# A change to a kernel

A Trainium2 kernel in raw Bass. Each change is traced through the code before it is run; then its result is given, and at the end why.

## The inputs

From the reference program:

~~~python
D_MODEL = 1024
BATCH = 1
SEQ = 512
DEPTH = 2
N_HEADS = 16
HEAD_DIM = D_MODEL // N_HEADS
D_FF = -(-8 * D_MODEL // (3 * 256)) * 256
N_A_LAYERS = DEPTH // 2
N_B_LAYERS = DEPTH - N_A_LAYERS
BLOCK = 128
ROPE_THETA = 10000.0
NORM_EPS = 1e-6
DILATED_BRANCHES = ((128, 1), (512, 4), (2048, 16))
DEPTH_2 = 1
CHUNK = 64
D_SHORT = D_MODEL
D_CONF = D_MODEL
SHORT_K = 3
CONF_K = 31
D_FF_2 = -(-8 * D_MODEL // (3 * 256)) * 256
N_MOD = 6
EPS = 1e-6
LN_EPS = 1e-5
SPLITS = (D_SHORT, 2 * D_SHORT, 3 * D_SHORT,
          3 * D_SHORT + D_CONF, 3 * D_SHORT + 2 * D_CONF,
          3 * D_SHORT + 2 * D_CONF + D_MODEL)
D_IN = 3 * D_SHORT + 2 * D_CONF + 2 * D_MODEL
_drawn_inputs = setup_inputs
def setup_inputs(seed=0):
    out = dict(first_inputs(seed))
    for name, value in second_inputs(seed + 1).items():
        if name != "x":
            out[name + "_2"] = value
    return out
def setup_inputs(seed=0):
    import zlib
    import numpy as np
    out = dict(_drawn_inputs(seed))
    spreads = {}
    factors = {'norm_mix': 3.285,
     'norm_kv': 8.0,
     'norm_ffn': 2.92,
     'norm_final': 2.728,
     'norm_mix_g_2': 3.016,
     'conv_conf_b_2': 27.103,
     'conf_ln_g_2': 51.937,
     'conf_ln_b_2': 183.037,
     'norm_ffn_g_2': 3.701}
    for name, (base, spread) in spreads.items():
        noise = np.random.default_rng([zlib.crc32(name.encode()), seed]).standard_normal(out[name].shape)
        drawn = base * np.exp(spread * noise) if base else spread * noise
        out[name] = __import__('jax').numpy.asarray(drawn.astype(out[name].dtype))
    for name, factor in factors.items():
        out[name] = (out[name] * factor).astype(out[name].dtype)
    return out
~~~

## The kernel

This version passes the check below. Parts that the changes do not touch are left out, as marked.

~~~python
from contextlib import ExitStack
import numpy as np
import concourse.bass as bass
from concourse import mybir
F32 = mybir.dt.float32
F32R = mybir.dt.float32r
BF16 = mybir.dt.bfloat16
ALU = mybir.AluOpType
ACT = mybir.ActivationFunctionType
P = 128
SEQ = 512
D = 1024
KD = D // P
# ... lines 14 to 21 left out
EPS = 1e-6
# ... lines 23 to 44 left out
V_MIX0, V_MIX1, V_KV, V_FFN0, V_FFN1, V_FIN, V_MIX2, V_CB, V_LG, V_LB, V_FFN2, V_FIN2, V_C, V_ADA = (
# ... lines 46 to 78 left out
def loop(eng, lo, hi, body, peel=False):
# ... lines 80 to 84 left out
def build_program(nc, x_t, const_d, vec_d, stream, ada_w, c_row, out_t):
    with ExitStack() as ctx:
        def sb(name, shape, dt=F32, stack=ctx):
            return stack.enter_context(nc.sbuf_tensor(name, shape, dt))
        def sem(name):
            return ctx.enter_context(nc.semaphore(name))
        h = sb("h", [P, KD, SEQ])
        xh, xl = sb("xh", [P, KD, SEQ], F32R), sb("xl", [P, KD, SEQ], F32R)
        yh, yl = sb("yh", [P, KD, SEQ], F32R), sb("yl", [P, KD, SEQ], F32R)
# ... lines 94 to 99 left out
        rstd = sb("rstd", [P, SEQ])
        ssum = sb("ssum", [P, SEQ])
# ... lines 102 to 120 left out
        x2h, x2l = sb("x2h", [P, KD, SEQ], F32R), sb("x2l", [P, KD, SEQ], F32R)
        with ExitStack() as r:
            qh, ql, kh, kl = [sb(n, [P, SEQ], F32R, r) for n in ("qh", "ql", "kh", "kl")]
# ... lines 124 to 133 left out
        csb, sgt = sb("csb", [P, SEQ]), sb("sgt", [P, SEQ])
        cv = sb("cv", [P, PADS + SEQ])
        G = [ctx.enter_context(nc.psum_tensor(f"G{s}", [P, SEQ], F32)) for s in range(2)]
        Z = [ctx.enter_context(nc.psum_tensor(f"Z{s}", [P, SEQ], F32)) for s in range(BANKS)]
        O = ctx.enter_context(nc.psum_tensor("O", [P, SEQ], F32))
# ... lines 139 to 143 left out
        evac = [sem("evac0"), sem("evac1")]
# ... lines 145 to 147 left out
        sq_ready, sq_added = sem("sq_ready"), sem("sq_added")
# ... lines 149 to 152 left out
        rstd_ready = sem("rstd_ready")
        wide, wide_rstd, wide_ln = sem("wide"), sem("wide_rstd"), sem("wide_ln")
# ... lines 155 to 162 left out
        x2_hi, x2_lo = sem("x2_hi"), sem("x2_lo")
        z_done = sem("z_done")
        stay_ready, take_ready = sem("stay_ready"), sem("take_ready")
        left, taken = sem("left"), sem("taken")
        pv_done = sem("pv_done")
        qk_hi, qk_lo = sem("qk_hi"), sem("qk_lo")
        v_tr, v_nat = sem("v_tr"), sem("v_nat")
        tables, swapped = sem("tables"), sem("swapped")
        o_hi, o_lo = sem("o_hi"), sem("o_lo")
        zmax, zneg, p_exp, rden = sem("zmax"), sem("zneg"), sem("p_exp"), sem("rden")
        half_bank = sem("half_bank")
        p_norm, p_tr = sem("p_norm"), sem("p_tr")
        p_cp_a, p_cp_d = sem("p_cp_a"), sem("p_cp_d")
        silu, a_raw, a_hi, a_lo = sem("silu"), sem("a_raw"), sem("a_hi"), sem("a_lo")
        ada_land = [sem(f"ada_land{s}") for s in range(ROWS)]
# ... lines 178 to 194 left out
            return buf[:, n, :] if isinstance(n, int) else buf[:, bass.ds(n, 1), :].rearrange("p a s -> p (a s)")
        def col(buf, n):
            return buf[:, n:n + 1] if isinstance(n, int) else buf[:, bass.ds(n, 1)]
        ident = con[:, C_ID:C_ID + P]
# ... lines 199 to 207 stand in the diff
        FIRST = (U_CONF, U_FFN[2])
        POOL_OUT = 3
        LAST_FILL = ({0: 0, 2: 1, 10: 8, 13: 10, 15: 11, 24: 14}, {0: 0, 4: 3, 12: 8, 15: 10, 17: 11, 24: 14})
        WF = Z[3]
        FIRST_V = Z[3]
# ... lines 213 to 276 left out
        def _(eng):
# ... lines 278 to 287 left out
            def square(n, s, count, src, ready, value):
                wait_apart(eng, ready, value, passed)
                if not isinstance(count, int) or count > 1:
                    wait_apart(eng, sq_added, count - 1, passed)
                eng.activation(sq[s][:, :], tile(src, n), ACT.Square).then_inc(sq_ready, 1)
            def residual(u0, rnd, gains=None, gains2=None, fin=False, last=False, pairs=KD // 2):
                def pair(u):
                    for s in range(2):
                        n = 2 * (u - u0) + s
                        split_hi(u + 1, s)
                        wait_apart(eng, evac[s], u + 1, passed)
                        if gains is not None:
                            eng.activation(tile(xh, n), tile(h, n), ACT.Copy,
                                           scale=col(vec, gains + n)).then_inc(x_hi, 1)
                        if gains2 is not None:
                            eng.activation(tile(x2h, n), tile(h, n), ACT.Copy,
                                           scale=col(vec, gains2 + n)).then_inc(x2_hi, 1)
                        if fin:
                            wait_apart(eng, sq2_added, n + 1, passed)
                            eng.activation(tmp[s][:, :], tile(h, n), ACT.Square,
                                           scale=col(gfe, n)).then_inc(sq2_ready, 1)
                        square(n, s, 8 * rnd + n, h, evac[s], u + 1)
                        if last:
                            eng.activation(tile(acc, n), tile(h, n), ACT.Copy,
                                           scale=col(vec, V_FIN2 + n)).then_inc(hg_ready, 1)
                with eng.Fori(u0, u0 + pairs) as u:
                    pair(u)
            def half_square(u, joint, rnd, s, half, second=False):
# ... lines 316 to 324 left out
                eng.wait_ge(sq_added, KD * rnd + n - 1)
# ... lines 326 to 330 left out
            def inverse_root(idx, rdx, total, out, eps, between, cols=slice(0, SEQ)):
                eng.wait_ge(wide, idx + 1)
                eng.activation(between[:, cols], total[:, cols], ACT.Ln, bias=epsc[:, eps:eps + 1],
                               scale=1.0 / D).then_inc(wide_ln, 1)
                eng.wait_ge(wide_ln, rdx + 1)
                eng.activation(out[:, cols], between[:, cols], ACT.Exp, scale=-0.5).then_inc(wide_rstd, 1)
            def attention(layer):
                base = PAIRS * layer
                def slot(i, par, gemm=True, attn=True):
                    p = 2 * i + par
                    a, gp = p - 1, p + base
                    def step(j):
                        g = 3 * par + j
                        return U_QKV[layer] + 3 * i + g // 2, g % 2
                    def split(j):
                        if gemm:
                            u, s = step(j)
                            split_hi(u + 1, s)
# ... lines 349 to 353 left out
                    def exp_b(hh):
                        eng.wait_ge(zneg, 2 * a + hh + 1)
                        for b in range(NB):
                            c, o = query_strip(hh, b)
                            w = BLK * (b + 1)
                            at = 16 * hh + b
                            eng.activation(ez[:, c, o:o + w], sp[:, c, o:o + w], ACT.Exp, bias=small[:, at + 4:at + 5],
                                           accum_out=small[:, at + 8:at + 9]).then_inc(p_exp, 1)
                    def copy_turned(c, turn):
                        eng.wait_ge(p_tr, BANKS * (gp - 1) + turn)
                        eng.activation(sp[:, c, :], Z[c][:, :], ACT.Copy).then_inc(p_cp_a, 1)
                    def copy_hi(dst, j):
                        if layer == 0:
                            u, s = step(j)
                            eng.wait_ge(evac[s], u + 1)
                        else:
                            eng.wait_ge(swapped, 64 * (2 * p + j + 1))
                        eng.activation(dst[:, :], qkv[j][:, :], ACT.Copy).then_inc(qk_hi, 1)
                    def values():
                        eng.wait_ge(v_tr, gp)
                        eng.activation(vn[:, :, :].rearrange("p b d -> p (b d)"), O[:, :], ACT.Copy).then_inc(v_nat, 1)
                    def out_hi():
                        wait_apart(eng, pv_done, gp, passed)
                        eng.activation(tile(yh, a), O[:, :], ACT.Copy).then_inc(o_hi, 1)
                    if layer == 0:
                        if attn:
                            sticks_a((0, 1, 2))
                            values()
                            sticks_a((3, 4))
                        split(0)
                        if attn:
                            copy_turned(1, 1)
                        else:
                            eng.wait_ge(gfe_sum, 2)
                            inverse_root(W_IN, R_IN, O, rstd, 0, csb)
                            eng.preload_act_table_set("sigmoid_and_others")
                        if gemm:
                            copy_hi(qh, 0)
                        if attn:
                            copy_turned(2, 3)
                            copy_turned(4, 5)
                        split(1)
                        if gemm:
                            copy_hi(kh, 1)
# ... lines 398 to 418 stand in the diff
                slot(0, 0, attn=False)
                with eng.Fori(0, PAIRS // 2 - 1) as i:
                    slot(i, 1)
                    slot(i + 1, 0)
                slot(PAIRS // 2 - 1, 1)
                slot(PAIRS // 2, 0, gemm=False)
# ... lines 425 to 427 left out
            def ffn(which, hid, last):
                u, f = U_FFN[which], FT * which
                for part, nt in enumerate(PARTS):
                    def unit(n, split=True):
                        v = n + u
                        if split:
# ... lines 434 to 440 left out
                        else:
                            eng.wait_ge(used, 2 * v + 1)
                            eng.wait_ge(evac[1], v)
                            eng.activation(sgt[:, :], G[0][:, :], ACT.Silu).then_inc(evac[0], 1)
                            if split:
                                split_hi(v + 1, 1)
                            wait_apart(eng, evac[1], v + 1, passed)
                            eng.activation(tile(hid, n), csb[:, :], ACT.Copy).then_inc(a_hi, 1)
# ... lines 449 to 453 left out
                    elif which < 2 and part < 2:
# ... lines 455 to 484 left out
            eng.preload_act_table_set("natural_log_exp_and_others")
# ... lines 486 to 493 left out
            for n in range(KD):
                eng.activation(first_sq[n], h[:, n, :], ACT.Square).then_inc(sq_ready, 1)
            attention(0)
# ... lines 497 to 504 stand in the diff
                eng.preload_act_table_set("natural_log_exp_and_others")
                eng.wait_ge(gfe_ready, 1)
                residual(u, Q_FIN, fin=True, pairs=KD // 2 - 1)
            ffn(1, yh, last_of_first)
# ... lines 509 to 517 left out
            inverse_root(W_MIXA, R_MIXA, O, rstd, 1, csb, HALVES[0])
# ... lines 519 to 522 left out
            inverse_root(W_MIXB, R_MIXB, O, rstd, 1, csb, HALVES[1])
# ... lines 524 to 526 left out
            inverse_root(W_FINB, R_FIN, Z[4], WF, 0, csb)
            def gate_conf(u):
                eng.wait_ge(used, 2 * u + 1)
                eng.wait_ge(evac[1], u)
                eng.activation(sgt[:, :], G[0][:, :], ACT.Sigmoid).then_inc(evac[0], 1)
# ... lines 532 to 536 left out
            with eng.Fori(0, KD // 2) as i:
                for par in range(2):
                    def step(j):
                        g = 3 * par + j
                        return U_SHORT + 3 * i + g // 2, g % 2
                    u, s = step(0)
# ... lines 543 to 546 left out
                    eng.activation(csb[:, :], G[s][:, :], ACT.Copy).then_inc(evac[s], 1)
# ... lines 548 to 551 left out
                    eng.activation(tile(yh, 2 * i + par), sq[0][:, :], ACT.Copy).then_inc(s_hi, 1)
            with eng.Fori(U_GA, U_GA + KD) as u:
# ... lines 554 to 556 left out
                eng.activation(sgt[:, :], G[0][:, :], ACT.Sigmoid).then_inc(evac[0], 1)
# ... lines 558 to 560 left out
            def keep_b(n):
# ... lines 562 to 564 left out
                eng.activation(sgb[:, n, :], G[s][:, :], ACT.Copy).then_inc(evac[s], 1)
# ... lines 566 to 568 left out
            def ln_hi(n):
# ... lines 570 to 573 left out
                eng.activation(yh[:, n, :], acc[:, n, :], ACT.Copy).then_inc(u_hi, 1)
# ... lines 575 to 626 left out
        def _(eng):
# ... lines 628 to 652 left out
            def operand_lo(hi, lo, n, gain, hi_sem, lo_sem, count):
# ... lines 654 to 656 left out
            def residual(u0, gate=None, x_before=None, x2_before=None, gains=None, gains2=None, pairs=KD // 2):
                def pair(u):
                    for s in range(2):
                        n = 2 * (u - u0) + s
                        eng.wait_ge(used, 2 * u + s + 1)
                        if gate is None:
                            eng.tensor_tensor(tile(h, n), G[s][:, :], tile(h, n), ALU.add).then_inc(evac[s], 1)
                        else:
                            eng.scalar_tensor_tensor(tile(h, n), G[s][:, :], col(modc, gate + n), tile(h, n),
                                                     ALU.mult, ALU.add).then_inc(evac[s], 1)
                        split_lo(u + 1, s)
                        if gains is not None:
                            eng.wait_ge(evac[s], u + 1)
                            operand_lo(xh, xl, n, col(vec, gains + n), x_hi, x_lo, x_before + n)
                        if gains2 is not None:
                            operand_lo(x2h, x2l, n, col(vec, gains2 + n), x2_hi, x2_lo, x2_before + n)
                with eng.Fori(u0, u0 + pairs) as u:
                    pair(u)
            def statistic(idx, eps, between=None):
                r = idx - (idx > S_MEAN)
                eng.wait_ge(stat, idx + 1)
                eng.tensor_scalar(var4[:, :], O[:, 0:NB], 1.0 / D, eps, ALU.mult, ALU.add).then_inc(var_ready, 1)
                eng.wait_ge(root_ready, r + 1)
                eng.tensor_tensor(tmp[0][:, :].rearrange("p (b t) -> p b t", b=NB),
                                  ident.unsqueeze(1).to_broadcast([P, NB, P]),
                                  root4[:, :].unsqueeze(2).to_broadcast([P, NB, P]), ALU.mult).then_inc(diag_ready, 1)
                if between is not None:
                    split_lo(*between)
                eng.wait_ge(spread, r + 1)
                eng.tensor_copy(rstd[:, :], O[:, :]).then_inc(rstd_ready, 1)
            def attention(layer):
                base = PAIRS * layer
                def slot(i, par, gemm=True, attn=True):
                    p = 2 * i + par
                    a, gp = p - 1, p + base
                    def step(j):
                        g = 3 * par + j
                        return U_QKV[layer] + 3 * i + g // 2, g % 2
                    def split_step(j):
                        u, s = step(j)
                        split_lo(u + 1, s)
                    def project(j, split=True):
                        u, s = step(j)
                        eng.wait_ge(used, 2 * u + s + 1)
                        if j < 2:
                            wait(eng, qk_lo, 2 * gp)
                        else:
                            wait(eng, v_tr, gp)
                        if layer == 1 and j < 2:
                            scale = (HD ** -0.5, 1.0)[j]
                            for dst, at in ((qkv[j], C_COS), (tmp[j], C_SIN)):
                                mm = eng.scalar_tensor_tensor(dst[:, :], G[s][:, :], scale, con[:, at:at + SEQ], ALU.mult,
                                                              ALU.mult)
                            mm.then_inc(evac[s], 1)
                        elif j == 0:
# ... lines 712 to 718 stand in the diff
                    def leave_a(c):
                        eng.wait_ge(stay_ready, BANKS * a + c + 1)
                        for o, w in ((0, 384), (384, 128)) if c < 2 else ((0, 256), (256, 256)) if c == 2 else ((0, SEQ),):
                            part = stay[:, c, o:o + w][:, ::-1]
                            eng.tensor_tensor_scan(part, part, ones[:, 0:1].to_broadcast([P, w]), 1.0, ALU.mult,
# ... lines 724 to 729 left out
                    def maxima_b(hh):
                        n = 2 * a + hh
                        for b in range(NB):
# ... lines 733 to 735 left out
                            eng.tensor_tensor_reduce(sp[:, c, o:o + w], Z[c][:, o:o + w], con[:, at:at + w], 1.0, -3e38,
                                                     ALU.add, ALU.max, small[:, 16 * hh + b:16 * hh + b + 1])\
# ... lines 738 to 752 left out
                    def copy_turned(c, turn):
                        eng.wait_ge(p_tr, BANKS * (gp - 1) + turn)
                        eng.tensor_copy(sp[:, c, :], Z[c][:, :]).then_inc(p_cp_d, 1)
                    def out_lo():
                        eng.wait_ge(o_hi, gp)
                        eng.tensor_tensor(tile(yl, a), O[:, :], f32(tile(yh, a)), ALU.subtract).then_inc(o_lo, 1)
                    if layer == 0:
# ... lines 760 to 770 left out
                        if not attn:
                            split_step(0)
                            eng.wait_ge(wide_rstd, W_IN + 1)
# ... lines 774 to 810 left out
            def ffn(which, last):
                u, f = U_FFN[which], FT * which
                for part, nt in enumerate(PARTS):
                    def hidden(v, split=True):
                        n = v - u
                        if which < 2:
                            eng.wait_ge(used, 2 * v + 1)
                            wait(eng, silu, n + f)
                            eng.tensor_tensor(gs[:, :], G[0][:, :], rstd[:, :], ALU.mult).then_inc(evac[0], 1)
# ... lines 820 to 823 left out
                            eng.tensor_tensor(us[:, :], G[1][:, :], rstd[:, :], ALU.mult).then_inc(evac[1], 1)
                            split_lo(v + 1, 1)
                        else:
# ... lines 827 to 831 left out
                            eng.tensor_tensor(csb[:, :], G[1][:, :], sgt[:, :], ALU.mult).then_inc(evac[1], 1)
# ... lines 833 to 844 left out
            def modulated(rnd, half, gm, shift, hi, lo, between=None):
# ... lines 846 to 849 left out
                def even_lo(i):
                    n = 2 * i
                    eng.wait_ge(mod_hi0, r + i + 1)
                    eng.scalar_tensor_tensor(lo[:, n, cols], Z[n % 4][:, cols], modc[:, shift + n:shift + n + 1],
                                             f32(hi[:, n, cols]), ALU.add, ALU.subtract).then_inc(mod_lo[0], 1)
# ... lines 855 to 864 left out
            def joint(u, j, rnd, root, gate, gm, shift, hi, lo):
# ... lines 866 to 870 left out
                for half in range(2):
                    eng.wait_ge(wide_rstd, root + half + 1)
# ... lines 873 to 876 left out
            def taps(t, part, parts):
                for k in range(-(-CONF_K * part // parts), -(-CONF_K * (part + 1) // parts)):
# ... lines 879 to 884 left out
                    else:
                        eng.wait_ge(tap_d, NV_OPS * t + k - 1)
                        eng.scalar_tensor_tensor(tile(acc, t) if k == CONF_K - 2 else total, window, weight, total,
                                                 ALU.mult, ALU.add).then_inc(tap_d, 1)
            def conv_end(t):
                eng.wait_ge(tap_d, NV_OPS * t + CONF_K)
                eng.scalar_tensor_tensor(tile(acc, t), chain[0][:, :], col(vec, V_CB + t), tile(acc, t), ALU.add,
                                         ALU.add).then_inc(tap_d, 1)
                eng.wait_ge(tap_d, NV_OPS * t + CONF_K + 1)
                eng.tensor_tensor(ssum[:, :], ssum[:, :], tile(acc, t), ALU.add).then_inc(tap_d, 1)
# ... lines 895 to 899 left out
            for n in range(1, KD):
                eng.wait_ge(sq_ready, n + 1)
                if n > 1:
                    eng.wait_ge(sq_added, n - 1)
                eng.tensor_tensor(ssum[:, :], first_sq[0] if n == 1 else ssum[:, :], first_sq[n],
                                  ALU.add).then_inc(sq_added, 2 if n == KD - 1 else 1)
# ... lines 906 to 909 left out
            residual(U_WO[0], x_before=KD, gains=V_FFN0)
            statistic(S_FFN0, EPS, between=(U_FFN[0] + 1, 0))
            eng.wait_ge(rstd_ready, 1)
            ffn(0, lambda u: residual(u, x_before=2 * KD, gains=V_MIX1, x2_before=0, gains2=V_KV))
            half = ADA_TILES
            eng.tensor_tensor(gfe[:, :], vec[:, V_FIN:V_FIN + KD], vec[:, V_FIN:V_FIN + KD], ALU.mult).then_inc(gfe_sum, 1)
            eng.wait_ge(ada_sum, half)
# ... lines 917 to 931 stand in the diff
                                  ALU.add).then_inc(modc_ready, 1)
                eng.wait_ge(modc_ready, 2)
                for at, scale, gain in ((0, M_SC1, V_MIX2), (KD, M_SC2, V_FFN2)):
                    eng.scalar_tensor_tensor(gmc[:, at:at + KD], modc[:, scale:scale + KD], 1.0, vec[:, gain:gain + KD],
                                             ALU.add, ALU.mult).then_inc(gmc_ready, 1)
                eng.wait_ge(gmc_ready, 1)
                eng.tensor_tensor(gmc[:, 0:KD], gmc[:, 0:KD], vec[:, V_FIN:V_FIN + KD], ALU.mult).then_inc(gmc_ready, 1)
                residual(u, pairs=KD // 2 - 1)
            ffn(1, last_of_first)
# ... lines 941 to 944 left out
            joint(U_CONF - 1, J_MIX, 0, R_MIXA, None, 0, M_SH1, xh, xl)
            eng.wait_ge(wide_rstd, R_FIN + 1)
            eng.wait_ge(padded, 2)
            def conf(t):
                for m in range(4):
# ... lines 950 to 953 left out
                    eng.tensor_tensor(tile(cin[:, :, PADC:], n), G[1][:, :], sgt[:, :], ALU.mult).then_inc(evac[1], 1)
# ... lines 955 to 960 left out
            def short(i):
                t = i + 2
                for par in range(2):
                    n = 2 * i + par
                    def step(j):
                        g = 3 * par + j
                        return U_SHORT + 3 * i + g // 2, g % 2
                    u, s = step(0)
# ... lines 969 to 974 left out
                    eng.tensor_tensor(cv[:, PADS:], G[s][:, :], csb[:, :], ALU.mult).then_inc(evac[s], 1)
                    uv, sv = u, s
                    taps(t, 3 * par + 1, 6)
                    for k in range(SHORT_K):
# ... lines 979 to 982 left out
                        else:
                            eng.wait_ge(s_tap, SHORT_K * n + k)
                            eng.scalar_tensor_tensor((Z[2] if k == 1 else sq[1])[:, :], cv[:, k:k + SEQ], weight,
                                                     Z[2][:, :], ALU.mult, ALU.add).then_inc(s_tap, 1)
# ... lines 987 to 989 left out
                    eng.tensor_tensor(sq[0][:, :], G[s][:, :], sq[1][:, :], ALU.mult).then_inc(evac[s], 1)
# ... lines 991 to 993 left out
                    eng.tensor_tensor(tile(yl, n), sq[0][:, :], f32(tile(yh, n)), ALU.subtract).then_inc(s_lo, 1)
                conv_end(t)
            loop(eng, 0, KD // 2, short, peel=True)
            def gate_a(n):
# ... lines 998 to 1000 left out
                eng.tensor_tensor(tile(ma, n), G[1][:, :], sgt[:, :], ALU.mult).then_inc(evac[1], 1)
# ... lines 1002 to 1011 left out
            def add_deviation(n):
                eng.wait_ge(sq_ready, KD * Q_VAR + n + 1)
                if n == 1:
                    eng.tensor_tensor(Z[0][:, :], sq[0][:, :], sq[1][:, :], ALU.add).then_inc(sq_added, 2)
                else:
                    eng.wait_ge(sq_added, KD * Q_VAR + n)
                    eng.tensor_tensor((Z[0] if n < KD - 1 else ssum)[:, :], Z[0][:, :], sq[n % 2][:, :],
                                      ALU.add).then_inc(sq_added, 1)
            eng.wait_ge(stat, S_MEAN + 1)
            eng.tensor_scalar(tmp[0][:, :], O[:, :], 1.0 / D, None, ALU.mult).then_inc(var_ready, 1)
            eng.wait_ge(var_ready, S_MEAN + 1)
# ... lines 1023 to 1025 left out
            for n in range(3, KD):
                centre(n)
                if n < KD - 1:
                    add_deviation(n - 2)
# ... lines 1030 to 1036 stand in the diff
                eng.tensor_tensor(yl[:, n, :], acc[:, n, :], f32(yh[:, n, :]), ALU.subtract).then_inc(u_lo, 1)
            ahead = 2
            for n in range(KD + ahead):
                if n < KD:
                    eng.tensor_tensor(acc[:, n, :], acc[:, n, :], rstd[:, :], ALU.mult).then_inc(ln_t, 1)
# ... lines 1042 to 1047 left out
            def mix(u):
                for s in range(2):
# ... lines 1050 to 1053 left out
                    eng.tensor_tensor(tmp[s][:, :], G[s][:, :], tile(sgb, n), ALU.mult).then_inc(evac[s], 1)
                    split_lo(u + 1, s)
                    eng.wait_ge(evac[s], u + 1)
                    eng.tensor_tensor(tmp[s][:, :], tmp[s][:, :], tile(ma, n), ALU.add).then_inc(mix_t, 1)
# ... lines 1058 to 1061 left out
            residual(U_OUT, gate=M_G1, pairs=KD // 2 - 1)
            joint(U_FFN[2] - 1, J_FFN, 1, R_FFNA, M_G1, KD, M_SH2, yh, yl)
            ffn(2, lambda u: residual(u, gate=M_G2, pairs=KD // 2 - 1))
# ... lines 1065 to 1067 left out
            for half, cols in enumerate(HALVES):
                eng.wait_ge(wide_rstd, R_OUTA + half + 1)
# ... lines 1070 to 1075 left out
        def _(eng):
            def clear(count):
                eng.memset(ssum[:, :], 0.0).then_inc(ss_clear, 1)
                eng.wait_ge(ss_clear, count + 1)
            def add_square(s, count):
                eng.wait_ge(sq_ready, count + 1)
                wait(eng, sq_added, count)
                eng.tensor_tensor(ssum[:, :], ssum[:, :], sq[s][:, :], ALU.add).then_inc(sq_added, 1)
            def add_second(s, n):
                eng.wait_ge(sq2_ready, n + 1)
                eng.wait_ge(sq2_added, n + 2)
                eng.tensor_tensor(ssum2, ssum2, tmp[s][:, :], ALU.add).then_inc(sq2_added, 1)
# ... lines 1088 to 1098 left out
            def add_half(joint, rnd, half, second=False):
                cols = HALVES[half]
                if second:
                    eng.wait_ge(sq2_ready, KD - 2 + 2 * half + 1)
                    eng.wait_ge(sq2_added, KD)
                    eng.tensor_tensor(ssum2[:, cols], ssum2[:, cols], tmp[0][:, cols], ALU.add).then_inc(sq2_added, 1)
                eng.wait_ge(half_sq, 3 * joint + 2 * half + 1)
                eng.wait_ge(sq_added, KD * rnd + KD - 2)
                eng.tensor_tensor(ssum[:, cols], ssum[:, cols], sq[0][:, cols], ALU.add).then_inc(half_added, 1)
            def clear_after(idx, added):
                eng.wait_ge(wide, idx + 1)
                eng.wait_ge(half_added, added)
                eng.memset(ssum[:, :], 0.0).then_inc(sq_added, 2)
            def modulated(rnd, hi, lo):
                for half, cols in enumerate(HALVES):
                    r = KD // 2 * (2 * rnd + half)
                    for i in range(KD // 2):
                        n = 2 * i + 1
                        eng.wait_ge(mod_hi1, r + i + 1)
                        eng.tensor_tensor(lo[:, n, cols], tmp[i % 2][:, cols], f32(hi[:, n, cols]), ALU.subtract)\
                           .then_inc(mod_lo[1], 1)
            def inverse_root(idx, cleared):
                eng.wait_ge(var_ready, idx + 1)
                eng.tensor_tensor(root4[:, :], var4[:, :], mhalf[:, 0:1].to_broadcast([P, NB]), ALU.pow)\
                   .then_inc(root_ready, 1)
                clear(cleared)
            def attention(layer):
                base = PAIRS * layer
                def slot(i, par, gemm=True, attn=True):
                    p = 2 * i + par
                    a, gp = p - 1, p + base
                    def lo(dst_h, dst_l, j):
                        eng.wait_ge(qk_hi, 2 * gp + j + 1)
                        eng.tensor_tensor(dst_l[:, :], qkv[j][:, :], f32(dst_h[:, :]),
                                          ALU.subtract).then_inc(qk_lo, 1)
                    def swap(j):
                        g = 3 * par + j
                        u, s = U_QKV[layer] + 3 * i + g // 2, g % 2
                        wait_apart(eng, evac[s], u + 1, passed)
                        for row in range(0, P, HD // 2):
                            other = row ^ (HD // 2)
                            eng.dma_start(qkv[j][row:row + HD // 2, :], tmp[j][other:other + HD // 2, :],
                                          accum_op=ALU.add).then_inc(swapped, 16)
                    if layer == 0:
                        if gemm:
# ... lines 1144 to 1150 stand in the diff
                            lo(kh, kl, 1)
                slot(0, 0, attn=False)
                with eng.Fori(0, PAIRS // 2 - 1) as i:
                    slot(i, 1)
                    slot(i + 1, 0)
                slot(PAIRS // 2 - 1, 1)
                slot(PAIRS // 2, 0, gemm=False)
# ... lines 1158 to 1160 left out
            def ffn(which, hid_h, hid_l, rnd):
                f = FT * which
                def hidden(m, part):
# ... lines 1164 to 1173 left out
                    else:
                        eng.wait_ge(a_hi, m + 1)
                        eng.tensor_tensor(tile(hid_l, n), csb[:, :], f32(tile(hid_h, n)), ALU.subtract)\
# ... lines 1177 to 1199 left out
            eng.memset(epsc[:, 0:1], EPS).then_inc(gfe_sum, 1)
            eng.memset(epsc[:, 1:2], EPS * EPS).then_inc(gfe_sum, 1)
            eng.wait_ge(wide, W_IN + 1)
            clear(1)
            attention(0)
            add_round(Q_FFN0)
# ... lines 1206 to 1212 stand in the diff
            inverse_root(S_FFN1, 4)
            eng.wait_ge(gfe_sum, 5)
            eng.tensor_tensor(gfe[:, :], gfe[:, :], phalf[:, 0:1].to_broadcast([P, KD]), ALU.pow).then_inc(gfe_ready, 1)
            ffn(1, yh, yl, Q_FIN)
# ... lines 1217 to 1220 left out
            clear_after(W_FINB, 2 * J_MIX + 2)
# ... lines 1222 to 1228 left out
            inverse_root(S_VAR, 5)
# ... lines 1230 to 1237 left out
            modulated(1, yh, yl)
            clear_after(W_FFNB, 2 * J_FFN + 2)
            ffn(2, xh, xl, Q_OUT)
            add_half(J_OUT, Q_OUT, 0)
            add_half(J_OUT, Q_OUT, 1)
            for half, cols in enumerate(HALVES):
                for n in range(POOL_OUT):
                    eng.wait_ge(hg_ready, n + 1)
                    eng.wait_ge(wide_rstd, R_OUTA + half + 1)
                    eng.tensor_tensor(h[:, n, cols], acc[:, n, cols], tmp[0][:, cols], ALU.mult).then_inc(done_p, 1)
        @block.tensor
        def _(eng):
            def product(u, s, src_h, src_l, ready, before, kt=KD, ks=None, bank=None, half=None, at=None, first=False,
                        done=used):
                cols = slice(0, SEQ) if half is None else HALVES[half]
                total = (G[s] if bank is None else bank)[:, cols if at is None else HALVES[at]]
                hi, lo = (fwh[s], fwl[s]) if first else (wh[s], wl[s])
                for k in (range(kt) if ks is None else ks):
                    if k == 0:
                        eng.wait_ge(w_lo, 2 * u + s + 1)
                        if bank is None:
                            wait(eng, evac[s], u)
                    if ready is mod_lo:
                        eng.wait_ge(ready[k % 2], before // 2 + k // 2 + 1)
                    else:
                        eng.wait_ge(ready, before + k + 1)
                    eng.matmul(total, hi[:, k, :], src_h[:, k, cols], start=k == 0, stop=False)
                    eng.matmul(total, hi[:, k, :], src_l[:, k, cols], start=False, stop=False)
                    mm = eng.matmul(total, lo[:, k, :], src_h[:, k, cols], start=False, stop=k == kt - 1)
                    if k == kt - 1 and done is not None:
                        mm.then_inc(done, 1)
# ... lines 1269 to 1276 left out
            def statistic(ready, count, total=ssum, at=0):
                eng.wait_ge(ready, count)
                for b in range(NB):
                    mm = eng.matmul(O[:, at + b:at + b + 1], total[:, BLK * b:BLK * b + BLK], ones[:, 0:1], start=True, stop=True)
                mm.then_inc(stat, 1)
            def wide_half(out, half, added, count, total, last, ready, value):
# ... lines 1283 to 1286 left out
                eng.matmul(out[:, cols], ones, last[:, cols], start=False, stop=True).then_inc(wide, 1)
# ... lines 1288 to 1306 left out
            def spread_root(idx):
                eng.wait_ge(diag_ready, idx - (idx > S_MEAN) + 1)
                eng.matmul(O[:, :], ones, tmp[0][:, :], start=True, stop=True).then_inc(spread, 1)
            def attention(layer):
                base = PAIRS * layer
                x_before = 2 * KD * layer
                def slot(i, par, gemm=True, attn=True):
                    p = 2 * i + par
                    a, gp, ap = p - 1, p + base, 1 - par
                    def step(j):
                        g = 3 * par + j
                        return U_QKV[layer] + 3 * i + g // 2, g % 2
                    def project(lo, hi):
                        if not gemm:
                            for m in range(LAST_FILL[layer][lo], LAST_FILL[layer][hi]):
                                product(U_WO[layer], m // 7, yh, yl, o_lo, base, ks=[m % 7])
                            return
                        for j in range(3):
                            ks = range(max(lo - 8 * j, 0), min(hi - 8 * j, 8))
                            u, s = step(j)
                            if len(ks) == 0:
                                continue
                            if layer == 1 and j > 0:
                                product(u, s, x2h, x2l, x2_lo, 0, ks=ks)
                            else:
                                product(u, s, xh, xl, x_lo, x_before, ks=ks)
# ... lines 1333 to 1373 left out
                    def weighted():
                        eng.wait_ge(v_nat, gp)
                        for b in (3, 2, 1, 0):
# ... lines 1377 to 1382 left out
                            for hh in range(2):
                                rows = slice(HD * hh, HD * hh + HD)
                                c, o = key_strip(hh, b)
                                mm = eng.matmul(O[rows, BLK * b:SEQ], vn[:, b, rows], sp[:, c, o:o + w],
                                                start=b == 3, stop=b == 0, skip_group_check=True)
                        mm.then_inc(pv_done, 1)
                    def values():
                        u, s = step(-1)
                        eng.wait_ge(evac[s], u + 1)
                        for b in range(NB):
                            mm = eng.transpose(O[:, BLK * b:BLK * b + BLK], qkv[2][:, BLK * b:BLK * b + BLK], ident)
                        mm.then_inc(v_tr, 1)
                    if layer == 0 and attn:
                        scores()
                        project(0, 2)
                        values()
                        project(2, 10)
                        turn_weights(0)
                        project(10, 13)
                        turn_weights(1)
                        project(13, 15)
                        weighted()
                        project(15, 24)
                    elif layer == 0:
                        project(0, 13)
                        eng.wait_ge(in_con, 16)
                        eng.wait_ge(sq_added, KD)
                        eng.matmul(O[:, :], ones, ssum[:, :], start=True, stop=True).then_inc(wide, 1)
                        project(13, 16)
                        product(1, 0, xh, xl, x_lo, 0, bank=FIRST_V)
                        eng.wait_ge(consts, 2)
                        eng.wait_ge(evac[0], 2)
                    elif attn:
                        project(0, 4)
                        scores()
                        values()
                        project(4, 12)
                        turn_weights(0)
                        project(12, 15)
                        turn_weights(1)
                        project(15, 17)
                        weighted()
# ... lines 1425 to 1434 stand in the diff
                    slot(i + 1, 0)
                slot(PAIRS // 2 - 1, 1)
                slot(PAIRS // 2, 0, gemm=False)
            def ffn(which, src_h, src_l, hid_h, hid_l, x_before, stat_idx=None, count=None, ready=x_lo):
                u, f = U_FFN[which], FT * which
                for part, nt in enumerate(PARTS):
                    if part == 0 and which == 2:
                        steps(u + 1, nt - 1, src_h, src_l, ready, x_before)
                    elif part == 0 and stat_idx is not None:
                        product(u, 0, src_h, src_l, ready, x_before)
                        statistic(sq_added, count)
                        product(u, 1, src_h, src_l, ready, x_before, ks=range(0, 7))
                        spread_root(stat_idx)
                        product(u, 1, src_h, src_l, ready, x_before, ks=range(7, KD))
                        steps(u + 1, 1, src_h, src_l, ready, x_before)
                    elif part == 0:
                        both(u, src_h, src_l, ready, x_before)
                        steps(u + 1, nt - 1, src_h, src_l, ready, x_before)
                    if which < 2 and part == 0:
                        steps(u + 2, nt - 2, src_h, src_l, ready, x_before)
                    elif part > 0:
                        steps(u, nt, src_h, src_l, ready, x_before)
                    u += nt
                    steps(u, KD // 2 - (which > 0 and part == 2), hid_h, hid_l, a_lo, f, nt)
                    u, f = u + KD // 2, f + nt
            def output(layer):
                for s in range(2):
                    product(U_WO[layer], s, yh, yl, o_lo, PAIRS * layer, ks=[KD - 1])
                steps(U_WO[layer] + 1, 3, yh, yl, o_lo, PAIRS * layer)
            attention(0)
            output(0)
            ffn(0, xh, xl, yh, yl, KD, S_FFN0, KD * (Q_FFN0 + 1))
            attention(1)
            output(1)
            ffn(1, xh, xl, yh, yl, 3 * KD, S_FFN1, KD * (Q_FFN1 + 1))
            joint(U_CONF - 1, yh, yl, a_lo, 2 * FT - PARTS[2], PARTS[2], lambda: wide_second(O, 0))
# ... lines 1471 to 1481 left out
            eng.matmul(O[:, :], ones, ssum[:, :], start=True, stop=True).then_inc(stat, 1)
# ... lines 1483 to 1498 left out
            eng.wait_ge(wide_ln, R_OUTA + 1)
# ... lines 1500 to 1554 left out
~~~

## The check

Each version is built for the chip and then run in the instruction-level simulator with its race detector on. The run must end, and the outputs must be finite and agree with the reference within bounds. A version can fail by a data race, a semaphore race, a deadlock, NaN or inf, wrong values, a read of memory that it has not written, or a refusal by the build. The simulator fills memory that was never written with NaN and refuses most reads of bytes that still belong to an earlier tile. The race detector takes semaphore waits and drains, with what follows from them, as order. Queue order serves between TensorE's matmuls and transposes, except in the row-tile case below; on another engine it does not order a compute instruction's write after an earlier compute instruction's read, whatever the distance. It also counts as data races, when nothing orders them, two engines on one PSUM bank and 32-partition quadrant, reads included; two matmuls from different row tiles of one tiling mode into one bank and quadrant; and two Pool instructions in which different Q7 cores both read or both write the same 16 partitions, the cores being counted from each operand's start partition. A wait on an engine's compute instruction covers its earlier compute instructions. Most reads of SBUF or PSUM bytes last written under another tensor's name are refused, padding included.

## Change 1, to the kernel above

~~~diff
--- before.py
+++ after.py
@@ -199,9 +199,9 @@
         ones = con[:, C_ONE:C_ONE + P]
         ssum2 = con[:, C_COUNT:C_COUNT + SEQ]
         Q_IN, Q_FFN0, Q_MID, Q_FFN1, Q_FIN, Q_VAR, Q_FFN2, Q_OUT = range(8)
-        S_FFN0, S_MID, S_FFN1, S_MEAN, S_VAR = range(5)
-        W_IN, W_MIXA, W_FINA, W_MIXB, W_FINB, W_FFNA, W_FFNB, W_OUTA, W_OUTB = range(9)
-        R_IN, R_MIXA, R_MIXB, R_FIN, R_FFNA, R_FFNB, R_OUTA, R_OUTB = range(8)
+        S_FFN0, S_FFN1, S_MEAN, S_VAR = range(4)
+        W_IN, W_MID, W_MIXA, W_FINA, W_MIXB, W_FINB, W_FFNA, W_FFNB, W_OUTA, W_OUTB = range(10)
+        R_IN, R_MID, R_MIXA, R_MIXB, R_FIN, R_FFNA, R_FFNB, R_OUTA, R_OUTB = range(9)
         J_MIX, J_FFN, J_OUT = range(3)
         HALVES = (slice(0, SEQ // 2), slice(SEQ // 2, SEQ))
         LATE = (Z[4], Z[3])
@@ -398,21 +398,25 @@
                         if attn:
                             out_hi()
                         split(2)
+                    elif not attn:
+                        inverse_root(W_MID, R_MID, O, rstd, 0, csb)
+                        split(0)
+                        split(1)
+                        copy_hi(qh, 0)
+                        split(2)
+                        copy_hi(kh, 1)
                     else:
-                        if attn:
-                            values()
-                            exp_b(0)
+                        values()
+                        exp_b(0)
                         split(0)
-                        if attn:
-                            exp_b(1)
-                            copy_turned(1, 1)
-                            copy_turned(2, 3)
-                            copy_turned(4, 5)
+                        exp_b(1)
+                        copy_turned(1, 1)
+                        copy_turned(2, 3)
+                        copy_turned(4, 5)
                         if gemm:
                             copy_hi(qh, 0)
                         split(1)
-                        if attn:
-                            out_hi()
+                        out_hi()
                         if gemm:
                             copy_hi(kh, 1)
                         split(2)
@@ -497,8 +501,10 @@
             residual(U_WO[0], Q_FFN0, V_FFN0)
             eng.wait_ge(in_c, 16)
             eng.activation(cs[:, :], cs[:, :], ACT.Silu).then_inc(cs_ready, 1)
-            ffn(0, yh, lambda u: residual(u, Q_MID, V_MIX1, V_KV))
-            eng.preload_act_table_set("natural_log_exp_and_others")
+            def last_of_zero(u):
+                eng.preload_act_table_set("natural_log_exp_and_others")
+                residual(u, Q_MID, V_MIX1, V_KV)
+            ffn(0, yh, last_of_zero)
             attention(1)
             residual(U_WO[1], Q_FFN1, V_FFN1)
             def last_of_first(u):
@@ -712,7 +718,7 @@
                             eng.scalar_tensor_tensor(qkv[j][:, :], G[s][:, :], HD ** -0.5, rstd[:, :], ALU.mult,
                                                      ALU.mult).then_inc(evac[s], 1)
                         else:
-                            bank = FIRST_V if layer == 0 and not attn and j == 2 else G[s]
+                            bank = FIRST_V if not attn and j == 2 else G[s]
                             eng.tensor_tensor(qkv[j][:, :], bank[:, :], rstd[:, :], ALU.mult).then_inc(evac[s], 1)
                         if split:
                             split_step(j)
@@ -917,15 +923,14 @@
             eng.tensor_tensor(modc[:, 0:half], adac[:, 0:half], vec[:, V_ADA:V_ADA + half], ALU.add).then_inc(modc_ready, 1)
             eng.wait_ge(gfe_sum, 4)
             eng.tensor_scalar(gfe[:, :], gfe[:, :], EPS, None, ALU.add).then_inc(gfe_sum, 1)
-            statistic(S_MID, EPS)
-            eng.wait_ge(rstd_ready, 2)
+            eng.wait_ge(wide_rstd, R_MID + 1)
             for at in (C_COS, C_SIN):
                 eng.tensor_tensor(con[:, at:at + SEQ], con[:, at:at + SEQ], rstd[:, :], ALU.mult).then_inc(tables, 1)
             eng.wait_ge(tables, 2)
             attention(1)
             residual(U_WO[1], x_before=3 * KD, gains=V_FFN1)
             statistic(S_FFN1, EPS, between=(U_FFN[1] + 1, 0))
-            eng.wait_ge(rstd_ready, 3)
+            eng.wait_ge(rstd_ready, 2)
             def last_of_first(u):
                 eng.wait_ge(ada_sum, 2 * half)
                 eng.tensor_tensor(modc[:, half:2 * half], adac[:, half:2 * half], vec[:, V_ADA + half:V_ADA + 2 * half],
@@ -1030,7 +1035,7 @@
             for n in range(KD - 3, KD):
                 add_deviation(n)
             statistic(S_VAR, LN_EPS)
-            eng.wait_ge(rstd_ready, 4)
+            eng.wait_ge(rstd_ready, 3)
             eng.wait_ge(centred, KD)
             def ln_lo(n):
                 eng.wait_ge(u_hi, n + 1)
@@ -1144,7 +1149,12 @@
                             lo(qh, ql, 0)
                             lo(kh, kl, 1)
                     else:
-                        if gemm:
+                        if not attn:
+                            swap(0)
+                            swap(1)
+                            lo(qh, ql, 0)
+                            lo(kh, kl, 1)
+                        elif gemm:
                             swap(0)
                             lo(qh, ql, 0)
                             swap(1)
@@ -1206,7 +1216,8 @@
             inverse_root(S_FFN0, 2)
             eng.wait_ge(cs_ready, 1)
             ffn(0, yh, yl, Q_MID)
-            inverse_root(S_MID, 3)
+            eng.wait_ge(wide, W_MID + 1)
+            clear(3)
             attention(1)
             add_round(Q_FFN1)
             eng.memset(ssum2, 0.0).then_inc(sq2_added, 2)
@@ -1425,10 +1436,12 @@
                         project(17, 24)
                     else:
                         project(0, 8)
-                        statistic(sq_added, KD * (Q_MID + 1))
-                        project(8, 10)
-                        spread_root(S_MID)
-                        project(10, 24)
+                        eng.wait_ge(sq_added, KD * (Q_MID + 1))
+                        eng.matmul(O[:, :], ones, ssum[:, :], start=True, stop=True).then_inc(wide, 1)
+                        project(8, 16)
+                        u, s = step(2)
+                        product(u, s, x2h, x2l, x2_lo, 0, bank=FIRST_V)
+                        eng.wait_ge(evac[s], u)
                 slot(0, 0, attn=False)
                 with eng.Fori(0, PAIRS // 2 - 1) as i:
                     slot(i, 1)
~~~

### Trace

1. The hunks in order.
 - Indices: `S_MID` goes; S_FFN0..S_VAR = 0..3. `W_MID`=1 and `R_MID`=1 enter, later W and R rise by one.
 - ACT slot, layer 1: the `not attn` arm does `inverse_root(W_MID, R_MID, O, rstd, 0, csb)`, split 0, split 1, copy qh, split 2, copy kh.
 - ACT: the table preload moves ahead of ffn(0)'s residual.
 - DVE project: V of both layers' first slot is read from `FIRST_V` = Z[3].
 - DVE: `statistic(S_MID)` becomes a wait on `wide_rstd`; `rstd_ready` waits become 2 and 3.
 - Pool slot, layer 1, first slot: swap(0), swap(1), then both `lo`.
 - Pool: `inverse_root(S_MID, 3)` becomes a `wide` wait plus `clear(3)`.
 - PE: a ones matmul into O with `wide`, project(8,16), the V product into Z[3], and a wait on evac.

2. Do the counters agree? `stat`: FFN0 gives 1, FFN1 2, the mean 3, the variance 4, against waits idx+1. For the variance r = 3-1 = 2, so `root_ready`, `diag_ready` and `spread` need 3: FFN0, FFN1, VAR. `var_ready` gets 4, the mean's scaling included. `rstd_ready` goes 1, 2, 3. The clears are 1, 2, 3, 4, 5 as before. `wide` after W_IN is 1, after MID 2, and `inverse_root` waits idx+1 = 2. `wide_ln` and `wide_rstd` reach 2 in the same way. Every printed count matches.

3. Is the new rstd right? O = sum over partitions of ssum on every partition; Ln(O/D + EPS) then Exp(-0.5·) gives the root. `epsc[:, 0:1]` holds EPS, and ACT waited `gfe_sum` 2 in layer 0. ACT writes rstd after DVE's ffn(0) reads of it: those precede the residual, its squares, `sq_added`, `wide`. DVE waits `wide_rstd` 2 before the tables. Copy and Square are filler in every set according to the Trainium skill's ScalarE page, so the earlier preload is harmless to the residual. This part holds.

4. O and csb. The next PE writer of O is `values()` in slot(0,1), which waits evac of V. DVE's V evacuation stands after its `wide_rstd` wait, so after Ln has read O. The ones matmul itself comes after `sq_added`. `clear(3)` on Pool waits `wide` 2, so ssum has been read. Ordered.

5. Can the first slot stall? Let U = U_QKV[1]. PE does step 0 (U,0) into G0, the ones matmul, then step 1 (U,1) into G1; both weights were split in the residual's last pair. ACT passes `wide`, then splits (U+1,0) and (U+1,1) as `used` rises. DVE evacuates q and k with the tables. PE's V product at (U+1,0) needs w_lo from DVE after q. Pool's swap(1) needs only evac[1] at U+1. ACT's split(2) needs the V product done at most. No cycle is visible; the exact DVE order of the layer-1 slot is left out.

6. Is the swap semaphore still unambiguous? Pool code: each `swap(j)` does `wait_apart(eng, evac[s], u + 1, passed)` and then four DMAs, each `.then_inc(swapped, 16)`, so 64 per swap. ACT's `copy_hi` waits `swapped, 64 * (2 * p + j + 1)`: 64 for q and 128 for k at p = 0.
 Before, Pool ran swap(0), lo(qh), swap(1). `lo(qh, ql, 0)` waits `qk_hi` at 2·gp+1, which ACT raises only after its own wait for 64 has passed. So swap(1) was issued only once all four DMAs of swap(0) had landed and been observed.
 In the later slots this order remains: at p = 1, swap(0) comes after lo(kh) of p = 0, which follows ACT's wait for 128.

7. The first slot now, by hand. Pool: swap(0) waits evac[0] ≥ U+1 and issues DMAs 1-4 into qkv[0]. swap(1) waits evac[1] ≥ U+1, which DVE raises on evacuating k from G1; neither DVE nor PE needs `swapped` or `qk_hi` of this pair for that. It issues DMAs 5-8 into qkv[1]. ACT meanwhile sits at or before `wait_ge(swapped, 64)`. Eight DMAs can be in flight on one semaphore, 128 in all.
 Which increments can make up 64? The Trainium skill's DMA page says each participating engine posts its own increment as its share lands, that two DMAs in flight on one semaphore let the later one's early completions fill the count, and that the same queue does not order two DMAs. So the count of 64 may consist of 60 from DMAs 1-4 and 4 from 5-8, with part of the accumulate into qkv[0] outstanding.
 Is there any edge from ACT's wait of 64 to swap(1)'s issue? That would have to run through evac[1]. ACT's split(1) comes before copy_hi(qh), and DVE's k evacuation needs `used` and the old `qk_lo` count 2·gp, which layer 0 satisfied. None runs through it. The wait for 64 can be met by different increments on this build.

8. `passed` in `wait_apart` has its body left out; the call names evac only, so it carries no wait on `swapped`.

9. Z[3] in the same slot. PE writes V there and ends with `eng.wait_ge(evac[s], u)`, u = U+1, s = 0. evac[0] = U+1 is q's evacuation; V's is U+2. Layer 0 waits `evac[0], 2`, which is u+1 for its u = 1, hence V's own. In slot(0,1) PE runs project(0,4), at (U+1,1), waiting evac[1] ≥ U+1, then `scores()`, which fills the Z banks, and only then `values()` with evac[0] ≥ U+2. Whether `scores()` writes Z[3] under some wait that covers DVE's V read lies in left-out lines. `qk_lo` does not cover it: it hangs on q and k. A possible unordered write over DVE's read of Z[3] remains, later than step 7's place.

10. Legality: ACT and DVE may read PSUM, Pool touches only SBUF in the changed lines, and the ones matmul has 512 fp32 columns, one bank. Nothing to refuse.

11. Weighing. Step 7 is met on every schedule in the first slot of layer 1: swap(1) is no longer held behind the wait for swap(0), so `swapped` ≥ 64 is ambiguous. Step 9's Z[3] race comes after it in time and depends on unseen waits. The forecast is a semaphore race on `swapped`, with a data race as the next candidate.

Verdict before the run: it fails with a semaphore race (chance of passing: 10 in 100).

### Result

The version failed with a semaphore race.

~~~text
SemaphoreRace: Activation (I-1874) waits for semaphore $162 swapped >= 64, which can be met by Pool (I-7166) (incremented it to 16), Pool (I-7167) (incremented it to 32), Pool (I-7168) (incremented it to 48), Pool (I-7169) (incremented it to 64) and also by Pool (I-7171) (incremented it to 80), Pool (I-7172) (incremented it to 96), Pool (I-7173) (incremented it to 112), Pool (I-7174) (incremented it to 128): on hardware the wait may pass after either.
~~~

## Trying a fix

Step 7 found it: Pool's I-7166 to I-7169 are `swap(0)`, I-7171 to I-7174 `swap(1)`, and I-1874 is `copy_hi(qh, 0)` waiting for 64. `lo(qh, ql, 0)` must stand between them again. Step 9's Z[3] wait must also reach `u + 1`, V's own evacuation.

~~~diff
--- before.py
+++ after.py
@@ -1150,10 +1150,5 @@
                             lo(kh, kl, 1)
                     else:
-                        if not attn:
-                            swap(0)
-                            swap(1)
-                            lo(qh, ql, 0)
-                            lo(kh, kl, 1)
-                        elif gemm:
+                        if gemm:
                             swap(0)
                             lo(qh, ql, 0)
@@ -1442,5 +1437,5 @@
                         u, s = step(2)
                         product(u, s, x2h, x2l, x2_lo, 0, bank=FIRST_V)
-                        eng.wait_ge(evac[s], u)
+                        eng.wait_ge(evac[s], u + 1)
                 slot(0, 0, attn=False)
                 with eng.Fori(0, PAIRS // 2 - 1) as i:
~~~

`lo(qh, ql, 0)` waits on `qk_hi`, raised after the wait for 64, so the increments of `swap(1)` follow that wait. The longer PE wait orders DVE's read of Z[3] before `scores()`; that evacuation needs only finished products and nothing from PE's next slot, so no cycle is visible. The wide root and the early V product stay. Left-out lines could still hide a race on rstd, csb or Z[3]. Chance of passing: 85 in 100.

The patched version passed the check.

The pass confirms that `lo(qh, ql, 0)` between the swaps removes the ambiguity; it was not run on a chip. The first hunk cures the race and gives up the early issue of `swap(1)`. The "must" in "must stand between them again" is stricter than the rule: separate semaphores for the two swaps, with their waits recounted, would also remove the ambiguity. "Step 9's Z[3] wait must also reach `u + 1`" guesses at left-out `scores()`: step 9 called the race only possible. No run tested that hunk alone, so it may add more order than needed.

## Why change 1 failed

A wait for 64 is sound when every increment that it does not count is ordered after the wait, or after the increments that it counts. In the passing kernel the first held: `lo(qh, ql, 0)` waits `qk_hi`, which ACT raises only after its wait has passed, and Pool issued `swap(1)` behind it.

The message reports that neither order held. The Trainium skill's DMA page supports the danger: engines post increments separately, and DMAs in flight that share a semaphore can fill each other's count. On a chip ACT could copy qkv[0] before its accumulates land (not run).

The trace in hindsight. Step 3 credits the Trainium skill's ScalarE page with too much: its list of functions found in every set names copy, but not Square. The failure does not turn on that. Step 7 decided it, with step 6 supplying the lost order. Step 8 rested on the left-out body of `wait_apart`; the result shows that no covering wait came from there. Step 9's doubt about Z[3] rested on the left-out `scores()` and stays unsettled for the failing version (not run with that wait alone). Its count holds: `eng.wait_ge(evac[s], u)` is met by q's evacuation. The patched version does not have that risk: PE waits for V's own evacuation, `u + 1`, before it goes on to the next slot.

To carry over. When a reorder lets a second batch of DMAs start before the first batch's waiter has been heard from, check whether both batches increment one semaphore. A threshold at the first batch's full count is sound if the later batch's increments are ordered after the earlier wait, or after the increments which that wait counts.
